# A change to a kernel

A Trainium2 kernel in raw Bass. Each change is traced through the code before it is run; then its result is given, and at the end why.

## The inputs

From the reference program:

~~~python
D_MODEL = 1024
BATCH = 1
SEQ = 512
DEPTH = 1
MIX_WIDTH = D_MODEL
MOBA_WIDTH = MIX_WIDTH // 2
MOBA_HEAD_DIM = 64
MOBA_HEADS = MOBA_WIDTH // MOBA_HEAD_DIM
MOBA_BLOCK = 256
MOBA_TOPK = 3
QUERY_CHUNK = 128
GDN_WIDTH = MIX_WIDTH - MOBA_WIDTH
GDN_HEAD_DIM = 128
GDN_HEADS = GDN_WIDTH // GDN_HEAD_DIM
GDN_CONV = 4
GDN_CHUNK = 64
IN_SPLITS = (MOBA_WIDTH,) * 4 + (GDN_WIDTH,) * 4 + (GDN_HEADS, GDN_HEADS)
IN_WIDTH = sum(IN_SPLITS)
RMS_EPS = 1e-6
NEG_INF = -1e30
A_HEADS = 4
A_DK = 128
A_DV = 128
A_CHUNK = 64
A_QK_W = A_HEADS * A_DK
A_V_W = A_HEADS * A_DV
B_HEADS = 8
B_KV_GROUPS = 2
B_HPG = B_HEADS // B_KV_GROUPS
B_HEAD_DIM = 64
B_Q_W = B_HEADS * B_HEAD_DIM
B_KV_W = B_KV_GROUPS * B_HEAD_DIM
CMP_LEN = 32
CMP_STRIDE = 16
CMP_HIDDEN = 256
SEL_LEN = 64
SEL_TOPK = 16
WINDOW = 512
Q_BLOCK = 128
FORCE_SCORE = 1e4
NEG = -1e30
ROPE_THETA = 500000.0
ROT_DIM = B_HEAD_DIM // 4
D_FF = 4 * D_MODEL
EPS = 1e-6
N_IN = int(sum(IN_SIZES))
def setup_inputs(seed=0):
    out = dict(first_inputs(seed))
    for name, value in second_inputs(seed + 1).items():
        if name != "x":
            out[name + "_2"] = value
    return out
def setup_inputs(seed=0):
    import zlib
    import numpy as np
    out = dict(_drawn_inputs(seed))
    spreads = {}
    factors = {'norm1_g_2': 5.4,
     'lb_param_2': 2.814,
     'hgrn_norm_g_2': 8.0,
     'cmp_pe_k_2': 8.0,
     'cmp_pe_v_2': 38.128,
     'cmp_w1_k_2': 2.87,
     'cmp_w2_k_2': 2.875,
     'norm2_g_2': 14.184,
     'final_g_2': 7.791}
    for name, (base, spread) in spreads.items():
        noise = np.random.default_rng([zlib.crc32(name.encode()), seed]).standard_normal(out[name].shape)
        drawn = base * np.exp(spread * noise) if base else spread * noise
        out[name] = __import__('jax').numpy.asarray(drawn.astype(out[name].dtype))
    for name, factor in factors.items():
        out[name] = (out[name] * factor).astype(out[name].dtype)
    return out
~~~

## The kernel

This version passes the check below. Parts that the changes do not touch are left out, as marked.

~~~python
from contextlib import ExitStack
import numpy as np
import concourse.bass as bass
from concourse import mybir
F32 = mybir.dt.float32
F32R = mybir.dt.float32r
I32 = mybir.dt.int32
ALU = mybir.AluOpType
ACT = mybir.ActivationFunctionType
AX = mybir.AxisListType.X
P = 128
T = 512
NT = T // P
D = 1024
KD = D // P
# ... lines 16 to 19 left out
HG, DG = 4, 128
# ... lines 21 to 116 left out
def two_blocks(nc, units, consts, params, x, w_ba, norm_post, final_g, positions, pe_kv, w1_kv, w2_kv, out):
# ... lines 118 to 122 left out
    with ctx:
# ... lines 124 to 138 left out
            return C[:, a:b]
        def param(name, k=0, n=1):
            a = PARAM_COLS[name][0] + k
            return PAR[:, a:a + n]
        ident = const("ident")
        PB = sb("feature_major", [P, 20, T], F32, 96)
        PA = sb("token_major", [P, 3, NT, NC], F32, 136)
        V1, Z1, DZ = PA[:, 0], PA[:, 1], PA[:, 2]
        xn = sb("normalized", [P, NT, D], F32, 160)
        wba = sb("w_ba_sb", [P, KD, 8], F32, 176)
        wba_hi = sb("w_ba_hi", [P, KD, P], F32R, 177)
        wba_lo = sb("w_ba_lo", [P, KD, P], F32R, 181)
        ba_row = sb("ba_row", [P, T], F32, 185)
        conv4 = sb("conv_sum", [P, 4, T], F32, 188)
        diag = sb("rstd_diagonal", [P, T], F32, 204)
        KM = sb("gdn_k_tok", [P, HG, NT, DG], F32, 160)
        VM = sb("gdn_v_tok", [P, HG, NT, DG], F32, 168)
        GO = sb("gdn_out", [P, NT, HG, DG], F32, 112)
        g_names = ("KT", "TG", "IB", "EG", "DEC", "AT", "INT", "QD", "KBG", "KDEC", "VB", "U", "TI", "S")
# ... lines 158 to 164 stand in the diff
            for n, home in of_half.items():
                G[n] = sb(f"gdn_{n}", [P, HG, DH], F32, 176 + 2 * g_names.index(home) + at)
        for n, home in (("TG_HI", "TG"), ("TG_LO", "EG"), ("IB_HI", "IB"), ("IB_LO", "TI")):
            G[n] = sb(f"gdn_{n}", [P, HG, DG], F32R, 176 + 2 * g_names.index(home))
        blocks = (slice(0, DH), slice(DH, P))
        ks1 = sb("k_split", [P, 4, 2, T], F32R, 96)
        key_slot = (2, 3, 0, 1)
        kt1 = sb("k_turned", [P, 4, 2, T], F32R, 160)
        q_st1 = [sb("q_split_1_even", [P, 2, T], F32R, 128), sb("q_split_1_odd", [P, 2, T], F32R, 132)]
        pr1 = sb("probs", [P, 4, T], F32, 180)
        pt1 = sb("probs_t", [P, 2, T], F32, 188)
        alibi = [sb("alibi_even", [P, T], F32, 176), sb("alibi_odd", [P, T], F32, 200)]
        mixed = sb("mixed", [P, NT, D], F32, 96)
        post_w = sb("norm_post_sb", [P, D], F32, 196)
        acc = [nc.alloc_psum_tensor(f"acc{b}", [P, NC], F32) for b in range(4)]
        aux = [nc.alloc_psum_tensor(f"aux{b}", [P, NC], F32) for b in range(4)]
        consts_in, ident_in, params_in = sem("consts_in"), sem("ident_in"), sem("params_in")
        diag_ready, row_summed, row_ready = sem("diag_ready"), sem("row_summed"), sem("row_ready")
        x_in = [sem(f"x_in{q}") for q in range(4)]
# ... lines 184 to 196 left out
        class Steps:
# ... lines 198 to 204 left out
            def loop(self, count, per, first=0):
                start = self.at
                with self.eng.Fori(first, first + count) as i:
                    self.at = i * per + (start - first * per)
                    before = self.made
                    yield i
                    assert self.made - before == per, (self.made - before, per)
                self.at = start + count * per
# ... lines 213 to 219 left out
        def weight_piece(pe, unit, j, b, k0, hi, lo, slab, first, last, tokens_out, halves=(0, 1)):
# ... lines 221 to 225 left out
            for kk in halves:
                k = k0 + kk
                cols = slice(b * P, (b + 1) * P)
                if tokens_out:
                    w = (w_hi[:, slot, kk], w_lo[:, slot, kk])
                    a = (hi[:, k, cols], lo[:, k, cols])
                    done = split_product(pe, acc[b][:], a, w, first and kk == 0, last and kk == 1)
                else:
                    w = (w_hi[:, slot, kk, cols], w_lo[:, slot, kk, cols])
                    a = (hi[:, k], lo[:, k])
                    done = split_product(pe, acc[b][:], w, a, first and kk == 0, last and kk == 1)
# ... lines 237 to 240 left out
            elif last:
# ... lines 242 to 250 left out
            def fill(n):
                end = min(at[0] + int(2 * n), 8 * units)
                while at[0] < end:
                    p, half = divmod(at[0], 2)
                    j, b = divmod(p, 4)
                    halves = (0, 1) if half == 0 and at[0] + 2 <= end else (half,)
                    weight_piece(pe, unit + j, j, b, 2 * j, hi, lo, slab, j == 0, j == units - 1, tokens_out, halves)
                    at[0] += len(halves)
# ... lines 259 to 297 left out
        def flip_hi_part(act, hi, chunks, count, weight, first=0):
            for k in range(first, chunks):
                act.wait_ge(flipped, count + k + 1)
                nc.scalar.activation(hi[:, k], aux[k % 4][:], ACT.Copy, scale=weight(k)).then_inc(flip_hi, 1)
        def flip_lo_chunk(eng, hi, lo, k, count, weight):
            eng.wait_ge(flip_hi, count + k + 1)
            nc.vector.scalar_tensor_tensor(out=lo[:, k], in0=aux[k % 4][:], scalar=weight(k),
                                           in1=hi[:, k].bitcast(F32), op0=ALU.mult,
                                           op1=ALU.subtract).then_inc(flip_lo, 1)
# ... lines 307 to 338 left out
        c_kbg, c_kdec, c_rq = small(208, 16), small(224, 16), small(240, 16)
# ... lines 340 to 359 left out
        def attention_on_tensor(pe, first, steps, B, score, values, fill, opening=lambda n: None):
# ... lines 361 to 398 left out
        def attention_on_scalar(act, first, steps, B, beside):
            def move(n):
                w = (n % NT + 1) * P
                act.wait_ge(probs_flipped, first + n + 1)
                nc.scalar.activation(B.pt[:, n % 2, :w], B.flips[n % len(B.flips)][:, :w],
                                     ACT.Copy).then_inc(probs_out, 1)
            for n in range(steps + B.lag):
                if n < steps:
# ... lines 407 to 410 left out
                    nc.scalar.activation(B.pr[:, n % B.ring, :w], B.pr[:, n % B.ring, :w], ACT.Exp,
                                         scale=-1.0, bias=nmin[:, m:m + 1],
# ... lines 413 to 416 left out
        def attention_on_vector(eng, first, steps, B, step, stage, parts, opened, bias, gate, result, beside):
# ... lines 418 to 423 left out
            def negate(n):
# ... lines 425 to 429 left out
                nc.vector.tensor_tensor_reduce(
                    out=B.pr[:, n % B.ring, :w], in0=B.scores[n % B.ring][:, :w], in1=bias(n)[:, T - w:],
                    scale=1.0, scalar=3.0e38, op0=ALU.add, op1=ALU.min,
# ... lines 433 to 439 left out
                    op = ALU.add
                    step(nc.vector.tensor_scalar(rs8[:, m:m + 1], rs8[:, m:m + 1], gate(n), None, ALU.mult))
                eng.wait_ge(weighed, first + n + 1)
                nc.vector.scalar_tensor_tensor(out=result(n), in0=B.values[n % len(B.values)][:, :DH],
                                               scalar=rs8[:, m:m + 1], in1=result(n),
                                               op0=ALU.mult, op1=op).then_inc(values_used, 1)
            for part in range(opened, parts):
                staged(0, part)
            for n in range(steps + B.ring):
                if n < steps:
                    negate(n)
                    if 1 <= n % 8 < 1 + parts and n < steps - 8:
                        staged(n // 8 + 1, n % 8 - 1)
                if n >= B.ring:
                    finish(n - B.ring)
                beside(n)
        post_in = sem("post_in")
        alibi_scaled = sem("alibi_scaled")
        first_turned, others_turned = sem("first_pair_turned"), sem("other_pairs_turned")
# ... lines 459 to 465 stand in the diff
            return bank[:].rearrange("p (h t) -> p h t", h=HG)
        def as_blocks(bank, rows=slice(0, P)):
            return bank[rows, 0:HG * DH].rearrange("p (h t) -> p h t", h=HG)
        def tile_of(buf, first, n):
            return buf[:, first:first + HG, bass.ts(n, P)]
        def heads(column):
            return column.rearrange("p (t h) -> p t h", h=HG)
        def spread(column, n):
            return column.unsqueeze(2).to_broadcast([P, HG, n])
        def each_head(table):
            return table.unsqueeze(1).to_broadcast([P, HG, table.shape[1]])
        moba_banks = Banks([aux[0], acc[0], aux[1], acc[1]], [aux[2], acc[2]], [aux[3], acc[3]], pr1, pt1)
        PB2 = sb("feature_major_2", [P, 16, T], F32, 96)
        PA2 = sb("token_major_2", [P, 3, NT, NC], F32, 128)
        VH, AG, VSW = PA2[:, 0], PA2[:, 1], PA2[:, 2]
        YB = sb("y_b", [P, NT, NC], F32, 152)
        OA = sb("hgrn_out", [P, NT, HG, DG], F32, 152)
        hn = ("B", "E", "KD0", "KD1", "KT0", "KT1", "QL0", "QL1", "KL0", "KL1", "KTM", "AM", "SS", "SQ")
        HB = {n: sb(f"hgrn_{n}", [P, T], F32, 160 + 2 * i) for i, n in enumerate(hn)}
# ... lines 485 to 547 left out
        def hgrn_head_on_tensor(pe, h, fill):
            KD, KT, QL, KL = (HB[f"{n}{h % 2}"] for n in ("KD", "KT", "QL", "KL"))
# ... lines 550 to 560 left out
            for t in range(NT):
# ... lines 562 to 564 left out
                nc.tensor.matmul(aux[1][0:CHUNKS, m:z], KT[:, a:m], qd[:, m:z], start=True, stop=True)
# ... lines 566 to 761 left out
        def hgrn_exps_on_scalar(act, h):
# ... lines 763 to 768 left out
            nc.scalar.activation(HB[f"KD{h % 2}"][:], HB["B"][:], ACT.Exp, scale=-1.0).then_inc(on["h_exps"], 1)
            act.wait_ge(on["h_tail"], h + 1)
            kt = HB[f"KT{h % 2}"]
            nc.scalar.activation(kt[:], kt[:], ACT.Exp).then_inc(on["h_et"], 1)
        def hgrn_head_on_scalar(act, h):
            act.wait_ge(on["h_ktflip"], h + 1)
            nc.scalar.activation(HB["KTM"][:], aux[0][:], ACT.Copy).then_inc(on["h_ktm"], 1)
            act.wait_ge(on["h_o"], h + 1)
            nc.scalar.activation(OA[:, :, h], aux[3][:].rearrange("p (t d) -> p t d", t=NT),
                                 ACT.Copy).then_inc(on["h_oa"], 1)
# ... lines 779 to 781 left out
        def act_second(act):
# ... lines 783 to 794 left out
            nc.scalar.activation(deviation, ss, ACT.Sqrt, scale=1.0 / D,
                                 bias=eps_col).then_inc(on["x2_squares"], 1)
            act.wait_ge(on["lb_in"], 1)
            nc.scalar.activation(c1, c1, ACT.Tanh, scale=0.5).then_inc(on["lb_tanh"], 1)
            for b in range(4):
                act.wait_ge(acc_out[b], SLAB_AI)
            nc.scalar.activation(PB2[:, 4:8], PB2[:, 4:8], ACT.Tanh, scale=0.5).then_inc(on["h_th"], 1)
            act.wait_ge(on["h_th"], 1)
            act.wait_ge(on["lb_done"], 1)
            for h in range(HG):
                nc.scalar.activation(LF[:, h], PB2[:, 4 + h], ACT.Ln, scale=c1[:, h:h + 1],
# ... lines 806 to 808 left out
            for b in range(4):
                wait_bank(act, b, SLAB_AI, U_AI + UPS - 1)
                nc.scalar.activation(VH[:, b], acc[b][:], ACT.Copy, scale=rstd[:, b:b + 1]).then_inc(acc_out[b], 1)
# ... lines 812 to 818 left out
            for h in range(HG):
# ... lines 820 to 822 left out
                for b in range(4):
                    wait_bank(act, b, h + SLAB_Q2, h * UPS + (U_Q2 + UPS - 1))
                    if h >= 2:
                        nc.scalar.activation(PA2[:, h - 1, b], acc[b][:], ACT.Copy,
                                             scale=rstd[:, b:b + 1]).then_inc(acc_out[b], 1)
                    else:
                        nc.scalar.activation(PB2[:, h * 4 + (8 + b)], acc[b][:], ACT.Copy).then_inc(acc_out[b], 1)
# ... lines 830 to 841 left out
            nc.scalar.activation(sg[:], VSW[:, :, 2 * P:2 * P + N_GATE], ACT.Tanh, scale=0.5)\
                .then_inc(on["gate_th"], 1)
            nc.scalar.activation(small(364, 1), rstd[:, 0:1], ACT.Gelu_apprx_tanh, scale=0.0)
            for kv in range(2):
# ... lines 846 to 853 left out
                nc.scalar.activation(hraw[kv][:], hid_bank[kv][:, 0:P], ACT.Copy).then_inc(on["hid_out"], 1)
# ... lines 855 to 871 left out
            for a in range(2):
                half = slice(2 * a, 2 * a + 2)
                act.wait_ge(on["c_flip"], a + 1)
                nc.scalar.activation(pct[:, half].rearrange("p t g q -> p (t g q)"), aux[2 + a][:],
                                     ACT.Copy).then_inc(on["c_flip_out"], 1)
            for t in range(NT):
                act.wait_ge(on["c_values"], t + 1)
                nc.scalar.activation(YB[:, t], aux[t % 2][:], ACT.Copy).then_inc(on["c_out"], 1)
            def gates_tanh(n, gate, at):
                for b in range(4):
                    act.wait_ge(acc_out[b], SLAB_GATE + n + 1)
                nc.scalar.activation(gate[:, at:at + 4], gate[:, at:at + 4], ACT.Tanh,
                                     scale=0.5).then_inc(on["gate_tanh"], 1)
# ... lines 885 to 891 left out
            with act.Fori(0, 2) as s:
                for b in range(4):
                    act.wait_ge(on["m_merged"], s * 4 + (b + 1))
                    nc.scalar.activation(mt_hi[:, s * 4 + b], gate_b[:, s * 4 + b], ACT.Copy, scale=0.5)\
# ... lines 896 to 901 left out
            with act.Fori(0, FF_HALVES) as f:
                with act.Fori(0, FF1_SLABS) as i:
# ... lines 904 to 907 left out
                    for b in range(4):
                        act.wait_ge(on["square_s"], f * 16 + i * 4 + (b + 1))
                        nc.scalar.activation(ff_hi[:, i * 4 + b], ff_s[:, b], ACT.Copy).then_inc(on["ffhi_s"], 1)
            act.dma_start(fin_w[:], final_g).then_inc(fin_in, 16)
            nc.scalar.activation(small(364, 1), rstd[:, 0:1], ACT.Sqrt, scale=0.0)
# ... lines 913 to 917 left out
            def first_half_scaled(t):
                act.wait_ge(on["last_scale"], t + 1)
                nc.scalar.activation(xn[:, t, 0:NC], xn[:, t, 0:NC], ACT.Copy,
                                     scale=last_y[t]).then_inc(on["final_s"], 1)
            for t in range(NT):
                squares_of_half(0, t)
            for t in range(NT):
                squares_of_half(1, t)
                nc.scalar.activation(deviation[:, t:t + 1], half_ss[:, 4 + t:5 + t], ACT.Sqrt, scale=1.0 / D,
# ... lines 927 to 931 left out
        def dve_second(eng, step):
# ... lines 933 to 968 left out
            V.tensor_tensor(c1, param("lb", 0, 4), param("lb", 4, 4), ALU.subtract).then_inc(on["lb_in"], 1)
# ... lines 970 to 990 left out
            def hgrn_gates_on_vector(h):
                B, E, KD, KT, QL, KL = HB["B"], HB["E"], *(HB[f"{n}{h % 2}"] for n in ("KD", "KT", "QL", "KL"))
# ... lines 993 to 1002 left out
                V.tensor_tensor(KT[:].rearrange("p (n s) -> p n s", s=CHUNKS),
                                b8[:, :, CHUNKS - 1:CHUNKS].to_broadcast([P, T // CHUNKS, CHUNKS]), b8,
                                ALU.subtract).then_inc(on["h_tail"], 1)
# ... lines 1006 to 1010 left out
                step(V.tensor_tensor(KT[:], k, KT[:], ALU.mult))
                if h >= 2:
                    eng.wait_ge(on["h_o"], h - 1)
                e4, kt4, kl4 = chunked(E), chunked(KT), chunked(KL)
# ... lines 1015 to 1068 left out
            step(V.tensor_scalar(h_ss, h_ss, 1.0 / DG, EPS, ALU.mult, ALU.add))
# ... lines 1070 to 1073 left out
            for g in range(2):
                V.tensor_tensor(ks2[halves_of[1 - g], :, g], PB2[halves_of[g], 13:15],
                                ks2[halves_of[g], :, g].bitcast(F32), ALU.subtract).then_inc(on["k_split_2"], 1)
# ... lines 1077 to 1089 left out
            for t in range(NT):
                step(V.tensor_tensor(OA[:, t], OA[:, t], spread(h_rs[:, t * HG:(t + 1) * HG], DG), ALU.mult))
# ... lines 1092 to 1131 left out
            for a in range(2):
# ... lines 1133 to 1139 left out
                V.tensor_tensor(lc[:, half], each_column(mn16), lc[:, half], ALU.subtract)\
# ... lines 1141 to 1153 left out
            def branch_stage(pair, part):
# ... lines 1155 to 1158 left out
                return V.scalar_tensor_tensor(out=both[other, g], in0=q[own], scalar=-DH ** -0.5,
                                              in1=both[own, g].bitcast(F32), op0=ALU.mult, op1=ALU.subtract)
# ... lines 1161 to 1192 left out
            def merged_lo(s, b):
                eng.wait_ge(on["mt_hi_s"], s * 4 + (b + 1))
                V.scalar_tensor_tensor(out=mt_lo[:, s * 4 + b], in0=gate_b[:, s * 4 + b], scalar=0.5,
                                       in1=mt_hi[:, s * 4 + b].bitcast(F32), op0=ALU.mult,
                                       op1=ALU.subtract).then_inc(on["mt_lo_s"], 1)
# ... lines 1198 to 1208 left out
            def add_to_residual(slab, last_unit, n, scale=None):
                for b in range(4):
                    wait_bank(eng, b, slab, last_unit)
                    cols = X[:, b, n * NC:(n + 1) * NC] if isinstance(n, int) else X[:, b, bass.ts(n, NC)]
                    if scale is None:
                        V.tensor_tensor(cols, cols, acc[b][:], ALU.add).then_inc(acc_out[b], 1)
                    else:
                        V.scalar_tensor_tensor(out=cols, in0=acc[b][:], scalar=scale[:, b:b + 1], in1=cols,
# ... lines 1217 to 1223 left out
            for f in range(FF_HALVES):
                with eng.Fori(0, FF1_SLABS) as i:
# ... lines 1226 to 1228 left out
                    for b in range(4):
                        eng.wait_ge(on["ffhi_s"], f * 16 + i * 4 + (b + 1))
                        V.tensor_tensor(ff_lo[:, i * 4 + b], ff_s[:, b], ff_hi[:, i * 4 + b].bitcast(F32),
                                        ALU.subtract).then_inc(on["fflo_s"], 1)
# ... lines 1233 to 1271 left out
        def _(sp):
# ... lines 1273 to 1291 left out
            def units_in(first, last):
                with sp.Fori(first, last) as i:
# ... lines 1294 to 1298 left out
            sp.wait_ge(on["merged"], 10 * (NT - 1) + 7)
# ... lines 1300 to 1307 left out
        def _(pool):
            def split(unit, i, j, reused, pieces):
# ... lines 1310 to 1316 left out
                if pieces == 1:
                    done = nc.gpsimd.tensor_tensor(w_lo[:, slot], raw[:, j], w_hi[:, slot].bitcast(F32), ALU.subtract)
                else:
                    for kk in range(2):
                        for first in (0, NC // 2):
                            cols = slice(first, first + NC // 2)
                            done = nc.gpsimd.tensor_tensor(w_lo[:, slot, kk, cols], raw[:, j, kk, cols],
                                                           w_hi[:, slot, kk, cols].bitcast(F32), ALU.subtract)
# ... lines 1325 to 1327 left out
            def beside_attention():
                for head in range(H1 - 2):
# ... lines 1330 to 1333 left out
                    if t >= 0:
                        if t == 0:
                            pool.wait_ge(on["go_rs_ready"], 1)
                            pool.wait_ge(on["z_silu"], 1)
                        nc.gpsimd.tensor_tensor(GO[:, t], GO[:, t], spread(go_rs[:, t * HG:(t + 1) * HG], DG),
                                                ALU.mult).then_inc(on["go_scaled"], 1)
                        pool.wait_ge(on["go_scaled"], t + 1)
                        nc.gpsimd.tensor_tensor(DZ[:, t], DZ[:, t], GO[:, t].rearrange("p h d -> p (h d)"),
                                                ALU.mult).then_inc(on["go_done"], 1)
            for j in range(RING):
                split(j, 0, j, j >= PARTS, 1)
            for first, last, pieces in ((UPS, U_O1, 4), (U_O1, U_O1 + RING, 4), (U_O1 + RING, U_B2, 4), (U_B2, U_B2 + RING, 4),
                                          (U_B2 + RING, U_O2, 4), (U_O2, N_UNITS, 1)):
                with pool.Fori(first // RING, last // RING) as i:
                    for j in range(RING):
                        if first == U_O1 and j == PARTS:
                            beside_attention()
                        if first == U_B2 and j == 1:
                            after_mid_norm()
# ... lines 1353 to 1362 stand in the diff
            for h in range(HG):
                nc.tensor.matmul(bank[:, h * P:(h + 1) * P], G["QD"][:, h], G["S"][:, h],
                                 start=True, stop=False)
                done = nc.tensor.matmul(bank[:, h * P:(h + 1) * P], G["INT"][:, h], G["VN"][:, h],
                                        start=False, stop=True)
            return done
        def delta_tile_on_tensor(pe, n, fill):
            def per_head(bank, left, right, start=True, stop=True):
                for h in range(HG):
                    done = nc.tensor.matmul(bank[:, h * P:(h + 1) * P], left(h), right(h), start=start, stop=stop)
                return done
            pe.wait_ge(on["tg_ready"], n + 1)
            nc.tensor.matmul(aux[0][:], ones_r[:], G["TG_HI"][:], start=True, stop=False)
            nc.tensor.matmul(aux[0][:], ones_r[:], G["TG_LO"][:], start=False, stop=True)
            nc.tensor.matmul(aux[1][:], ones_r[:], G["IB_HI"][:], start=True, stop=False)
            nc.tensor.matmul(aux[1][:], ones_r[:], G["IB_LO"][:], start=False, stop=True).then_inc(on["row_sums"], 1)
            fill(1.5)
            pe.wait_ge(on["o_out"], n + 1)
            per_head(aux[2], lambda h: G["KT"][:, h], lambda h: G["KT"][:, h])
            per_head(aux[3], lambda h: G["KT"][:, h],
                     lambda h: PB[:, h, bass.ts(n, P)]).then_inc(on["qk_ready"], 1)
            fill(4.5)
            pe.wait_ge(on["u0"], n + 1)
            def per_block(bank, left, right):
                for h in range(HG):
                    for rows in blocks:
                        done = nc.tensor.matmul(bank[rows, h * DH:(h + 1) * DH], left[rows, h], right[rows, h],
                                                start=True, stop=True)
                return done
            upper, lower = blocks
            for h in range(HG):
                for rows in blocks:
                    done = nc.tensor.matmul(aux[0][rows, h * DH:(h + 1) * DH], G["UB"][rows, h], ident[rows, rows],
                                            start=True, stop=True)
            done.then_inc(on["t0"], 1)
            fill(1)
            pe.wait_ge(on["t0_out"], n + 1)
            for m in range(5):
                pe.wait_ge(on["masked"], n * 5 + m + 1)
# ... lines 1402 to 1408 stand in the diff
                per_block(aux[2], G["UB"], G["XS"]).then_inc(on["tx_ready"], 1)
                per_block(aux[3], G["XS"], G["UB"]).then_inc(on["tx_ready"], 1)
                fill(0.5)
            pe.wait_ge(on["merged"], n * 10 + 9)
            for h in range(HG):
                done = nc.tensor.matmul(aux[1][lower, h * DH:(h + 1) * DH], G["CROSS"][upper, h], G["TB"][upper, h],
                                        start=True, stop=True)
            done.then_inc(on["x_ready"], 1)
            fill(0.5)
            pe.wait_ge(on["x_out"], n * 6 + 6)
            pe.wait_ge(on["merged"], n * 10 + 10)
            for h in range(HG):
# ... lines 1421 to 1437 stand in the diff
        def _(pe):
            for count in (*acc_ready, scored):
                pe.sem_inc(count, 1)
            pe.wait_ge(ident_in, 16)
            def chunk_ready(k):
                pe.wait_ge(x_in[k // 2], 16)
            opening_slab(pe, U_D1, SLAB_D1, False, FLIP1, chunk_ready, 0)
            with pe.Fori(1, D1_SLABS) as i:
                weight_slab(pe, i * UPS + U_D1, ht_hi, ht_lo, i + SLAB_D1, False)
            fill = slab_in_pieces(pe, U_DZ, ht_hi, ht_lo, SLAB_DZ, True)
            def flip_convolved(first, last):
                for n in range(first, last):
                    pe.wait_ge(on["conv_silu"], n + 2)
                    if n >= 2:
                        pe.wait_ge(on["g_copy"], n - 1)
                    for t in range(NT):
                        done = nc.tensor.transpose(aux[n % 2][:, t * P:(t + 1) * P],
                                                   PB[:, n, t * P:(t + 1) * P], ident)
                    done.then_inc(on["g_flip"], 1)
# ... lines 1457 to 1502 left out
            attention_on_tensor(pe, MOBA, STEPS, moba_banks, moba_score,
                                lambda n, j: V1[:, j, n // NT * DH:(n // NT + 1) * DH], output_read,
                                last_tile_output)
            pe.wait_ge(on["go_done"], NT)
            pe.wait_ge(values_used, MOBA + STEPS + 1)
            flip_on_tensor(pe, lambda t, k: PA[:, 1 + k // 4, t, (k % 4) * P:(k % 4 + 1) * P], KD, FLIP_MIXED)
            with pe.Fori(0, O1_SLABS) as i:
                weight_slab(pe, i * UPS + U_O1, ht_hi, ht_lo, i + SLAB_O1, True, operand=(flip_lo, FLIP_MIXED))
            pe_second(pe)
        def delta_tile_on_scalar(act, n, beside_root, beside_level=lambda m: None, beside_values=lambda: None):
            act.wait_ge(on["row_sums"], n + 1)
            nc.scalar.activation(G["EG"][:], aux[0][:], ACT.Exp).then_inc(on["e_ready"], 1)
            act.wait_ge(on["dec_in"], n + 1)
            nc.scalar.activation(G["DEC"][:], G["DEC"][:], ACT.Exp).then_inc(on["dec_ready"], 1)
            beside_root()
            act.wait_ge(on["t0"], n + 1)
            nc.scalar.activation(G["TB"][:], as_blocks(aux[0]), ACT.Copy).then_inc(on["t0_out"], 1)
            for m in range(6):
                rows = slice(0, P) if m < 5 else blocks[1]
# ... lines 1522 to 1529 stand in the diff
            nc.scalar.activation(G["VN"][:], aux[1][:], ACT.Copy).then_inc(on["vn_out"], 1)
        @block.scalar
        def _(act):
            for count in (*acc_out, on["conv_silu"]):
                act.sem_inc(count, 1)
            act.dma_start(C[:, 0:P], consts[:, 0:P]).then_inc(ident_in, 16)
            act.dma_start(PAR[:], params).then_inc(params_in, 16)
            act.wait_ge(params_in, 16)
            flip_hi_part(act, ht_hi, 4, FLIP1, lambda k: param("norm_pre", k))
            for q in range(4):
                act.wait_ge(x_in[q], 16)
            for t in range(NT):
                nc.scalar.activation(xn[:, t], X[:, t], ACT.Square,
                                     accum_out=ss[:, t:t + 1]).then_inc(on["x_squares"], 1)
            flip_hi_part(act, ht_hi, KD, FLIP1, lambda k: param("norm_pre", k), first=4)
            def convolved(c, b):
                act.wait_ge(on["conv_done"], c + 1)
                alone(act)
                nc.scalar.activation(PB[:, c], conv4[:, b], ACT.Silu).then_inc(on["conv_silu"], 1)
            def tokens_of(n):
# ... lines 1550 to 1554 left out
                elif n < 8:
                    nc.scalar.activation(sq[:, n - 4], aux[n % 2][:], ACT.Square).then_inc(on["g_square"], 1)
                    nc.scalar.activation(KM[:, n - 4], aux[n % 2][:], ACT.Copy).then_inc(on["g_copy"], 1)
                else:
                    nc.scalar.activation(VM[:, n - 8], aux[n % 2][:], ACT.Copy).then_inc(on["g_copy"], 1)
# ... lines 1560 to 1570 left out
            nc.scalar.activation(ba_row[0:8], aux[2][0:8, :], ACT.Copy).then_inc(on["ba_row_out"], 1)
# ... lines 1572 to 1575 left out
            bv = ba.rearrange("p (t c) -> p t c", c=8)
            nc.scalar.activation(heads(beta), bv[:, :, 0:4], ACT.Tanh, scale=0.5).then_inc(on["ba_tanh"], 1)
            nc.scalar.activation(nega, param("a_log", 0, HG), ACT.Exp).then_inc(on["ba_tanh"], 1)
            nc.scalar.activation(t32[:, 0:16], t32[:, 0:16], ACT.Exp, scale=-1.0).then_inc(on["ba_exps"], 1)
            act.wait_ge(on["ba_exps"], 1)
            nc.scalar.activation(t32[:, 16:32], t32[:, 0:16], ACT.Ln, bias=1.0).then_inc(on["sp_log"], 1)
            for n in range(6, 10):
                tokens_of(n)
            act.wait_ge(on["gate_cols"], 1)
            nc.scalar.activation(eg, aux[2][:, 0:16], ACT.Exp).then_inc(on["gate_exps"], 1)
            nc.scalar.activation(egl, aux[2][:, 16:32], ACT.Exp).then_inc(on["gate_exps"], 1)
            tokens_of(10)
            tokens_of(11)
            act.wait_ge(on["gate_done"], 1)
            nc.scalar.activation(dl, dl, ACT.Exp).then_inc(on["gate_exps"], 1)
            for b in range(4):
                wait_bank(act, b, SLAB_DZ, U_DZ + UPS - 1)
                nc.scalar.activation(DZ[:, b], acc[b][:], ACT.Copy, scale=rstd[:, b:b + 1]).then_inc(acc_out[b], 1)
            def gate_of_output():
                for b in range(4):
                    act.wait_ge(acc_out[b], SLAB_Q1)
                nc.scalar.activation(DZ, DZ, ACT.Silu).then_inc(on["z_silu"], 1)
            def alibi_beside(m):
                if m == 0:
                    nc.scalar.activation(alibi[0][:], const("alibi"), ACT.Copy)
                if m == 6:
                    nc.scalar.activation(alibi[1][:], const("alibi"), ACT.Copy, scale=0.5)
            def tile_on_scalar(n, by_token):
                delta_tile_on_scalar(act, n, lambda: None)
                for b in range(4):
                    wait_bank(act, b, n + SLAB_Q1, n * UPS + (U_Q1 + UPS - 1))
                    if by_token:
                        nc.scalar.activation(PA[:, n + -2, b], acc[b][:], ACT.Copy,
                                             scale=rstd[:, b:b + 1]).then_inc(acc_out[b], 1)
                    else:
                        nc.scalar.activation(PB[:, n * 4 + (12 + b)], acc[b][:], ACT.Copy).then_inc(acc_out[b], 1)
            def last_tile_on_scalar(n):
                def gated():
                    for b in range(4):
                        wait_bank(act, b, n + SLAB_Q1, n * UPS + (U_Q1 + UPS - 1))
                        nc.scalar.activation(Z1[:, b], acc[b][:], ACT.Silu,
                                             scale=rstd[:, b:b + 1]).then_inc(acc_out[b], 1)
                    nc.scalar.activation(small(364, 1), rstd[:, 0:1], ACT.Exp, scale=0.0)
                delta_tile_on_scalar(act, n, gate_of_output, alibi_beside, gated)
            def squares_of_tile(n):
                act.wait_ge(on["o_out"], n + 2)
# ... lines 1622 to 1627 left out
            def square_last_output(n):
                if n == 2:
                    act.wait_ge(on["o_out"], NT + 1)
                    nc.scalar.activation(G["KBG"][:], GO[:, NT - 1], ACT.Square).then_inc(on["o_square"], 1)
# ... lines 1632 to 1634 left out
            nc.scalar.activation(small(364, 1), rstd[:, 0:1], ACT.Sqrt, scale=0.0)
            for n in range(O1_SLABS):
                for b in range(4):
# ... lines 1638 to 1641 left out
                    if n:
                        act.wait_ge(acc_out[3], SLAB_O1 + 1)
                        act.wait_ge(on["mixed_squares"], 4 + 2 * b + 1)
                        nc.scalar.activation(deviation[:, b:b + 1], half_ss[:, 4 + b:5 + b], ACT.Sqrt, scale=1.0 / D,
# ... lines 1646 to 1648 left out
        def _(eng):
# ... lines 1650 to 1673 left out
            V.tensor_tensor(wba_lo[:, :, 0:8], wba[:], wba_hi[:, :, 0:8].bitcast(F32),
                            ALU.subtract).then_inc(on["ba_split"], 1)
# ... lines 1676 to 1697 left out
            for i in step.loop(2, 12):
# ... lines 1699 to 1728 left out
            def prepare_tile(n):
                four = bass.ts(n, HG)
                for part, column in (("HI", split_high[:, 0:16]), ("LO", split_low[:, 0:16])):
                    step(V.tensor_tensor(G["TG_" + part][:], each_head(const("tri")), spread(column[:, four], P),
                                         ALU.mult))
                step(V.tensor_copy(G["KT"][:], tile_of(PB, 4, n)))
                step(V.tensor_tensor(G["IB_HI"][:], each_head(ident), spread(split_high[:, 16:32][:, four], P), ALU.mult))
                V.tensor_tensor(G["IB_LO"][:], each_head(ident), spread(split_low[:, 16:32][:, four], P),
# ... lines 1737 to 1746 left out
            for k, column in enumerate((gcol, c_bk)):
                part = slice(16 * k, 16 * k + 16)
                step(V.tensor_copy(split_r[:, part], column))
                step(V.tensor_tensor(split_low[:, part], column, split_high[:, part], ALU.subtract))
            prepare_tile(0)
            step(V.tensor_scalar(c_rq, rq, DG ** -0.5, None, ALU.mult))
            eng.wait_ge(on["gate_exps"], 2)
            step(V.tensor_tensor(c_kbg, c_bk, eg, ALU.mult))
            step(V.tensor_copy(t32, aux[2][:, 0:32]))
            V.tensor_tensor(dl, t32[:, 16:32], t32[:, 0:16], ALU.subtract).then_inc(on["gate_done"], 1)
            eng.wait_ge(on["gate_exps"], 3)
            step(V.tensor_tensor(c_kdec, rk, dl, ALU.mult))
            step(V.memset(G["S"][:], 0.0))
            step(V.memset(G["U"][:], 0.0))
            def delta_tile_on_vector(n, beside, after_solved, last):
                four = bass.ts(n, HG)
# ... lines 1763 to 1765 left out
                step(V.tensor_tensor(G["DEC"][:], row_decay, spread(gc_col[:, four], P), ALU.subtract))
                V.tensor_tensor(G["DEC"][:], G["DEC"][:], each_head(const("future")),
# ... lines 1768 to 1770 left out
                step(V.tensor_tensor(G["DEC"][:], G["DEC"][:], spread(rk[:, four], P), ALU.mult))
                step(V.tensor_tensor(G["AT"][:], as_heads(aux[2]), G["DEC"][:], ALU.mult))
                gain = as_heads(aux[1])
# ... lines 1774 to 1777 left out
                V.tensor_tensor(G["UB"][:], each_head(const("ident_blocks")), G["MA0"][:],
                                ALU.subtract).then_inc(on["u0"], 1)
                def mask_level(m):
                    V.tensor_tensor(G[f"MA{(m + 1) % 2}"][:], G["AB"][:], each_head(const(f"level{LEVELS[m + 1]}")),
                                    ALU.mult).then_inc(on["masked"], 1)
                step(V.tensor_tensor(G["CROSS"][upper], gain[upper, :, lower], G["AT"][upper, :, lower], ALU.mult))
                step(V.tensor_tensor(G["INT"][:], as_heads(aux[3]), G["DEC"][:], ALU.mult))
                mask_level(0)
                eng.wait_ge(on["u0"], n + 1)
                mask_level(1)
                eng.wait_ge(on["t0_out"], n + 1)
                for m in range(5):
                    eng.wait_ge(on["tx_ready"], n * 11 + 2 * m + 1)
                    V.tensor_tensor(G["TB"][:], G["TB"][:], as_blocks(aux[2]), ALU.subtract).then_inc(on["merged"], 1)
                    eng.wait_ge(on["tx_ready"], n * 11 + 2 * m + 2)
                    if m < 4:
                        V.tensor_tensor(G["UB"][:], G["UB"][:], as_blocks(aux[3]),
                                        ALU.subtract).then_inc(on["merged"], 1)
                    else:
                        step(V.tensor_tensor(G["U"][lower, :, lower], G["UB"][lower], as_blocks(aux[3], lower),
                                             ALU.subtract))
                        V.tensor_tensor(G["U"][upper, :, upper], G["UB"][upper], as_blocks(aux[3], upper),
# ... lines 1800 to 1811 stand in the diff
                                ALU.mult).then_inc(on["solved"], 1)
                after_solved(n)
                if last:
                    return
                eng.wait_ge(on["o_ready"], n + 1)
                step(V.tensor_tensor(G["S"][:], G["S"][:], spread(egl[:, four], DG), ALU.mult))
                step(V.tensor_tensor(G["S"][:], G["S"][:], as_heads(aux[3]), ALU.add))
                V.tensor_tensor(GO[:, n], as_heads(aux[2]), spread(c_rq[:, four], DG),
                                ALU.mult).then_inc(on["o_out"], 1)
                squares_summed(n, four, G["AT"])
            def squares_summed(n, four, squares):
                eng.wait_ge(on["o_square"], n + 1)
                step(V.tensor_reduce(go_ss[:, four], squares[:], AX, ALU.add))
            own_rows = (slice(0, DH), slice(DH, P))
            def round_keys(m):
                step(V.tensor_tensor(PB[:, 16 + m], PB[:, 16 + m], R[:], ALU.mult))
                for g in range(2):
                    step(V.tensor_copy(ks1[own_rows[g], key_slot[m], g], PB[own_rows[g], 16 + m]))
            def rest_of_keys(m):
                for g in range(2):
                    rest = V.tensor_tensor(ks1[own_rows[1 - g], key_slot[m], g], PB[own_rows[g], 16 + m],
                                           ks1[own_rows[g], key_slot[m], g].bitcast(F32), ALU.subtract)
                    if g == 0:
                        step(rest)
                rest.then_inc(on["k_split_1"], 1)
            def moba_stage(pair, part):
                q, both = PB[:, 12 + pair], q_st1[pair % 2]
                if part == 0:
                    return V.scalar_tensor_tensor(out=q, in0=q, scalar=-DH ** -0.5, in1=R[:],
                                                  op0=ALU.mult, op1=ALU.mult)
                g = (part - 1) % 2
                own, other = own_rows[g], own_rows[1 - g]
# ... lines 1844 to 1850 stand in the diff
                for b in range(4):
                    eng.wait_ge(acc_out[b], SLAB_Q1 + 2)
                round_keys(0)
                rest_of_keys(0)
                round_keys(1)
            def beside_last(m):
                if m == 0:
                    rest_of_keys(1)
                if m == 1:
                    eng.wait_ge(on["k_split_1"], 2)
                    for part in range(3):
                        step(moba_stage(0, part))
                if m == 2:
                    step(moba_stage(0, 3))
                if m == 3:
                    moba_stage(0, 4).then_inc(q_staged, 1)
            def last_keys(n):
                for pair in (2, 3):
                    round_keys(pair)
                    rest_of_keys(pair)
                eng.wait_ge(on["k_split_1"], 4)
            delta_tile_on_vector(NT - 2, lambda m: None, first_keys, False)
            delta_tile_on_vector(NT - 1, beside_last, last_keys, True)
            eng.wait_ge(on["x_out"], 6 * NT - 4)
            def moba_bias(n):
                head = n // NT
                if head >= 2 and n % NT == 0:
                    eng.wait_ge(alibi_scaled, head - 1)
                return alibi[head % 2]
            def beside(n):
                four = slice((NT - 1) * HG, NT * HG)
                if n == 1:
                    eng.wait_ge(on["o_ready"], NT)
                    V.tensor_tensor(GO[:, NT - 1], as_heads(aux[3]), spread(c_rq[:, four], DG),
                                    ALU.mult).then_inc(on["o_out"], 1)
                if n == 4:
                    squares_summed(NT - 1, four, G["KBG"])
                if n == 3:
                    eng.wait_ge(on["vn_out"], NT)
                    for b in range(4):
                        eng.wait_ge(acc_out[b], SLAB_O1)
                if n == 5:
                    step(V.tensor_scalar(go_ss, go_ss, 1.0 / DG, EPS, ALU.mult, ALU.add))
                    rsqrt(step, go_ss, go_rs, t32[:, 0:16])
                    eng.sem_inc(on["go_rs_ready"], 1)
            attention_on_vector(eng, MOBA, STEPS, moba_banks, step, moba_stage, 5, 5, moba_bias, None,
# ... lines 1897 to 1905 left out
            def residual_part(t, first, last):
                V.scalar_tensor_tensor(out=X[:, t, first:last], in0=mixed[:, t, first:last], scalar=rstd[:, t:t + 1],
                                       in1=X[:, t, first:last], op0=ALU.mult,
# ... lines 1909 to 1918 left out
            for first, last in ((256, 512), (512, 1024)):
                for t in range(NT):
                    residual_part(t, first, last)
# ... lines 1922 to 1982 left out
~~~

## The check

Each version is built for the chip and then run in the instruction-level simulator with its race detector on. The run must end, and the outputs must be finite and agree with the reference within bounds. A version can fail by a data race, a semaphore race, a deadlock, NaN or inf, wrong values, a read of memory that it has not written, or a refusal by the build. The simulator fills memory that was never written with NaN and refuses most reads of bytes that still belong to an earlier tile.

## Change 1, to the kernel above

~~~diff
--- before.py
+++ after.py
@@ -158,7 +158,6 @@
         G = {n: sb(f"gdn_{n}", [P, HG, DG], F32, 176 + 2 * i) for i, n in enumerate(g_names)}
         sq = sb("gdn_squares", [P, 4, NT, DG], F32, 196)
         G["VN"] = sb("gdn_new_values", [P, HG, DG], F32, 204)
-        G["WN"] = G["DEC"]
         g_first = {"MA0": "TG", "MA1": "IB", "XS": "EG", "TB": "TI"}
         g_second = {"UB": "IB", "CROSS": "EG", "AB": "TI"}
         for of_half, at in ((g_first, 0), (g_second, 1)):
@@ -459,7 +458,7 @@
         names = ("x_squares ba_split ba_product ba_row_out ba_flipped ba_tanh ba_in ba_exps "
                  "sp_log conv_done conv_silu k_split_1 go_rs_ready go_scaled g_flip g_copy g_square g_reduced gate_sums "
                  "gate_cols gate_exps gate_done tg_ready row_sums qk_ready e_ready dec_in dec_ready u0 "
-                 "t0 t0_out masked merged x_ready x_out tx_ready solved wt_ready wn_out vn_ready vn_out "
+                 "t0 t0_out masked merged x_ready x_out tx_ready solved ks_ready vn_ready vn_out "
                  "o_ready o_out o_square z_silu mixed_squares post_done go_done ").split()
         on = {n: sem(n) for n in names}
         def as_heads(bank):
@@ -1353,10 +1352,8 @@
                         split(i * RING + j, i, j, True, pieces)
         def new_values_on_tensor(pe, n):
             for h in range(HG):
-                nc.tensor.matmul(aux[1][:, h * P:(h + 1) * P], G["U"][:, h], G["VB"][:, h],
-                                 start=True, stop=False)
-                done = nc.tensor.matmul(aux[1][:, h * P:(h + 1) * P], G["WN"][:, h], G["S"][:, h],
-                                        start=False, stop=True)
+                done = nc.tensor.matmul(aux[1][:, h * P:(h + 1) * P], G["U"][:, h], G["VB"][:, h],
+                                        start=True, stop=True)
             done.then_inc(on["vn_ready"], 1)
         def output_on_tensor(pe, n, bank):
             pe.wait_ge(on["vn_out"], n + 1)
@@ -1402,7 +1399,10 @@
                 if m:
                     pe.wait_ge(on["merged"], n * 10 + 2 * m - 1)
                 per_block(aux[1], G[f"MA{(m + 1) % 2}"], G["TB"]).then_inc(on["x_ready"], 1)
-                fill(0.5)
+                if m == 0:
+                    per_head(aux[0], lambda h: G["KT"][:, h], lambda h: G["S"][:, h]).then_inc(on["ks_ready"], 1)
+                else:
+                    fill(0.5)
                 pe.wait_ge(on["x_out"], n * 6 + m + 1)
                 if m:
                     pe.wait_ge(on["merged"], n * 10 + 2 * m)
@@ -1421,17 +1421,13 @@
                 done = nc.tensor.matmul(aux[3][upper, h * DH:(h + 1) * DH], G["XS"][lower, h], G["U"][lower, h, DH:P],
                                         start=True, stop=True)
             done.then_inc(on["tx_ready"], 1)
-            fill(0.5)
+            fill(1)
             pe.wait_ge(on["solved"], n + 1)
-            per_head(aux[0], lambda h: G["KBG"][:, h], lambda h: G["U"][:, h]).then_inc(on["wt_ready"], 1)
             if n == NT - 1:
                 fill(3)
-                pe.wait_ge(on["wn_out"], n + 1)
                 return
-            fill(1)
-            pe.wait_ge(on["wn_out"], n + 1)
             new_values_on_tensor(pe, n)
-            fill(2)
+            fill(3)
             output_on_tensor(pe, n, aux[2])
             per_head(aux[3], lambda h: G["KDEC"][:, h], lambda h: G["VN"][:, h]).then_inc(on["o_ready"], 1)
         @block.tensor
@@ -1522,8 +1518,6 @@
                 act.wait_ge(on["x_ready"], n * 6 + m + 1)
                 nc.scalar.activation(G["XS"][rows], as_blocks(aux[1], rows), ACT.Copy).then_inc(on["x_out"], 1)
                 beside_level(m)
-            act.wait_ge(on["wt_ready"], n + 1)
-            nc.scalar.activation(G["WN"][:], aux[0][:], ACT.Copy, scale=-1.0).then_inc(on["wn_out"], 1)
             beside_level(6)
             beside_values()
             act.wait_ge(on["vn_ready"], n + 1)
@@ -1800,12 +1794,15 @@
                                         ALU.subtract).then_inc(on["merged"], 1)
                     if m < 3:
                         mask_level(m + 2)
-                    if m == 0:
-                        step(V.tensor_tensor(G["KBG"][:], KM[:, :, n], spread(c_kbg[:, four], DG), ALU.mult))
-                    if m == 1 and not last:
+                    if m == 0 and not last:
                         step(V.tensor_tensor(G["KDEC"][:], KM[:, :, n], spread(c_kdec[:, four], DG), ALU.mult))
+                    if m == 1:
+                        eng.wait_ge(on["ks_ready"], n + 1)
+                        step(V.tensor_tensor(G["KBG"][:], as_heads(aux[0]), spread(c_kbg[:, four], DG), ALU.mult))
                     if m == 2:
                         step(V.tensor_tensor(G["VB"][:], VM[:, :, n], spread(beta[:, four], DG), ALU.mult))
+                    if m == 3:
+                        step(V.tensor_tensor(G["VB"][:], G["VB"][:], G["KBG"][:], ALU.subtract))
                     beside(m)
                 eng.wait_ge(on["tx_ready"], n * 11 + 11)
                 V.tensor_scalar(G["U"][upper, :, lower], as_blocks(aux[3], upper), -1.0, None,
@@ -1844,7 +1841,7 @@
                 if part < 3:
                     return V.tensor_copy(both[own, g], q[own])
                 return V.tensor_tensor(both[other, g], q[own], both[own, g].bitcast(F32), ALU.subtract)
-            for n in step.loop(NT - 2, 20):
+            for n in step.loop(NT - 2, 21):
                 delta_tile_on_vector(n, lambda m: None, lambda n: prepare_tile(n + 1), False)
             def first_keys(n):
                 prepare_tile(n + 1)
~~~

### Trace

1. The diff in order.
- `G["WN"]`, the alias of DEC, is removed.
- Semaphores `wt_ready` and `wn_out` leave the list and `ks_ready` enters.
- `new_values_on_tensor`: one matmul per head into aux[1], U by VB, with start and stop both set.
- PE level loop: at m == 0, four matmuls KT by S into aux[0], then `ks_ready`; `fill(0.5)` stays for the other levels.
- PE tail: the KBG by U product into aux[0] and both `wn_out` waits go; the fills are resized.
- ACT: the `wt_ready` wait and the WN copy go, directly before `beside_level(6)`.
- DVE: KDEC moves to m == 0; KBG is now aux[0] times c_kbg at m == 1 after `ks_ready`; VB -= KBG at m == 3.
- The step count per trip goes from 20 to 21.

2. Is the algebra the same? Old: VN = U^T VB - (KBG^T U)^T S, which is U^T (VB - KBG S), with KBG = KM scaled per token. New: lhsT = KT [feature, token], rhs = S [feature, value], so aux[0] = K S with tokens on the partitions, scaled by c_kbg. KM is the copy of the transposed `PB[:, n]` for n = 4..7, and KT is `tile_of(PB, 4, n)`, the same raw keys. Equal up to rounding, and the shapes [P, 4, 128] fit one 2 KiB bank.

3. Does the loop's assert hold? Steps in the old body: KBG, KDEC and VB, three. New body with `last` False: KDEC at m=0, KBG at m=1, VB at m=2, VB at m=3, four. 20 + 1 = 21, so the assert is met.

4. Is S ready for the early read? For tile 0, `step(V.memset(G["S"][:], 0.0))` precedes the DVE's `u0` increment, and PE has passed `pe.wait_ge(on["u0"], n + 1)`. For tile 1, S is scaled and added to under `step` before `o_out`, and PE waits for `o_out` and `u0` of its tile. The next write of S waits `o_ready` n+1, which PE raises after the KS product. Ordered both ways.

5. Is aux[0] free at m == 0? Its previous content is the UB transposes, columns 0..255, read by ACT into TB with `t0_out`; `pe.wait_ge(on["t0_out"], n + 1)` stands before the level loop. The earlier row sums were read by ACT for EG, whose read precedes TB's on the ACT queue, before `t0_out`. The DVE reads aux[0] at m == 1 after `ks_ready` n+1, and that step precedes `solved`; the next tile's PE write waits `tg_ready` from a later `prepare_tile`. In the last tile `pe.wait_ge(on["solved"], n + 1)` still precedes the attention's use of aux[0]. This bank is guarded.

6. Could the new wait deadlock? Tile 0: PE issues x_ready 1, then KS and `ks_ready` 1, then waits x_out 1. DVE at m=1 waits tx_ready 3 and 4 and then ks_ready 1, which PE raised a level earlier. PE at m=2 waits merged 3, raised before the DVE's new wait; merged 4 also precedes it. In the last tile, n = 3, `ks_ready` reaches 4, which is what the DVE wants. There is no cycle.

7. KBG, KDEC and VB lifetimes. KDEC at m=0 of tile n+1 overwrites what PE read before `o_ready` n+1, for which the DVE waited. VB's readers are the new_values matmuls of the earlier tile, also before that `o_ready`. KBG is now read only by DVE, under steps, and the subtraction sits two levels after its write. VB - KBG finishes before `solved`, so PE reads finished data. The DVE operands are legal: one PSUM input and one SBUF scalar column.

8. ACT lost its wait before `beside_level(6)`. In the last tile that call writes `alibi[1]` at 200, two KiB, over the TI slot: TB at 200 and AB at 201. Is anything still reading them? AB is read by `mask_level`, whose last call, index 4 at m == 2, precedes merged 9. TB's last DVE update raises merged 9, and its last PE reader is the CROSS by TB product, whose `x_ready` ACT waited for at m = 5. After that U is built from UB and aux[3]. Nothing printed reads TB later, so this write is still ordered.

9. The new read of KT. Which buffers share its bytes? KT is index 0 of `g_names`, so it starts at 176 + 0 and takes 4*128*4 = 2048 bytes, 176 to 178. `alibi` is `sb("alibi_even", [P, T], F32, 176)`, 512*4 = 2048 bytes, exactly the same range. `alibi_beside` has `if m == 0: nc.scalar.activation(alibi[0][:], const("alibi"), ACT.Copy)`, with no wait of its own.

10. When does it run? `last_tile_on_scalar` passes `alibi_beside` as `beside_level`. ACT in tile n = 3 at m = 0: `act.wait_ge(on["x_ready"], n * 6 + m + 1)` = 19, the XS copy with `x_out`, then `beside_level(0)` overwrites 176..178. PE in the same tile: the per_block into aux[1] raises x_ready to 19, and only afterwards issues `per_head(aux[0], lambda h: G["KT"][:, h], ...)`, raising `ks_ready`. The KS product is not guarded by `n < NT - 1`; it runs in the last tile too.

11. Is there any edge between the two? ACT's last knowledge of PE is x_ready 19, attached to a matmul issued before the KS group. ACT never waits for `ks_ready`; only the DVE does, at m == 1. PE's completion in program order puts KS after x_ready 19, so it does not help. In the other direction, PE waits x_out 19 after KS, but that is raised by the XS copy, before the alibi copy. So a read of KT by PE and a write of the same bytes by ACT are unordered. Before the change KT's last readers were the qk products, issued before x_ready 19, and the placement was safe. The Trainium skill's architecture overview says engines are independent and that unsynced access to one memory is a real hazard.

12. Do earlier tiles share this? `tile_on_scalar` leaves `beside_level` at its empty default, so tiles 0..2 do not write 176. `prepare_tile(n + 1)` rewrites KT on DVE after `solved`, and the DVE has waited `ks_ready`, so that is ordered. Only the last tile is exposed.

13. Weighing. The algebra, step count, aux[0], S and the semaphore counts close. The alibi copy over KT against the new KT read in the last tile is missing an edge on every schedule, and a race detector should report it. If the write landed early the keys would also be wrong, but the race is met first. The forecast is a data race.

Verdict before the run: it fails with a data race (chance of passing: 4 in 100).

### Result

The version failed with a data race.

~~~text
RaceCondition: Single-core race (core 0)
WRITE(alibi_even_105) without proper synchronization with prior op READ(gdn_KT_72) which is PE instruction #1360, but this WRITE is only synchronized with PE instructions through #1357.
Prior Instruction I-2121 :  PE Matmult out=[dt.float32@aux0_set+256:[[512, 128], [1, 128]]] in=[dt.float32@gdn_S_85_set+256:[[512, 128], [1, 128]], dt.float32@gdn_KT_72_set+256:[[512, 128], [1, 128]]] start_tensor_calc=True stop_tensor_calc=True tile_size=(128, 128) tile_position=(0, 0) 
Current Instruction I-6961 : ACT Activation out=[dt.float32@alibi_even_105_set:[[512, 128], [1, 512]]] in=[dt.float32@consts_sb_49_set+1088:[[2369, 128], [1, 512]], 0, 1, 0] func=ActivationFunctionType.Copy 
~~~

## Trying a fix

Steps 9 to 11 found it: `alibi_even_105` is `alibi[0]`, `gdn_KT_72` is the new KS operand. PE #1360 is the prior read; ACT's write is synchronized only through #1357. ACT must wait for `ks_ready` NT before that copy, keeping the copy before `x_out` 20, which DVE counts.

~~~diff
--- before.py
+++ after.py
@@ -1592,4 +1592,5 @@
             def alibi_beside(m):
                 if m == 0:
+                    act.wait_ge(on["ks_ready"], NT)
                     nc.scalar.activation(alibi[0][:], const("alibi"), ACT.Copy)
                 if m == 6:
~~~

`ks_ready` reaches 4 on the last KS matmul of the last tile, so the alibi write follows every read of KT. PE needs nothing from ACT between `x_ready` 19 and that increment, so no cycle arises. No count or buffer changes, and DVE's wait for `x_out` 20 still covers the copy. The remaining risk is a second fault behind the first, such as an edge lost with `wt_ready` or `wn_out` in a left-out line. Chance of passing: 87 in 100.

The patched version passed the check.

The pass confirms that ACT's wait for `ks_ready` NT closes the race on KT's bytes and brings no deadlock in the simulator; the patched version was not run on a chip. It is a cure with only the edge that was missing. The `alibi[1]` copy needs no such wait: `x_ready` 24 already stands before it.

## Why change 1 failed

The deciding rule comes from the architecture page of the Trainium skill: engines are ordered only by semaphores. A wait therefore covers what its counted increment follows, and nothing that the producer issues later. Before the change, KT's last reads on PE were the qk products, in front of `x_ready` 19, so ACT's existing wait protected the copy.

A chip could be harmed too: an early write would feed alibi values into the last tile's K·S product. How often it would land early is not run.

The trace in hindsight. The forecast was right, and steps 9 to 11 decided it. Step 8 rests partly on left-out lines, as its "Nothing printed reads TB later" admits. The patched version keeps that `alibi[1]` copy at m = 6 and passed, which settles the doubt for the checker.

To carry over. When a change adds a later read of a buffer, list every tensor placed at the same bytes and check that each writer that must come after the new read is ordered behind it, by its own wait, through a chain of waits or, on the reader's own engine, by an explicit drain. If a wait is added in front of that writer, check that the increment does not itself depend on what the writer's engine does next.
